# A change to a kernel

A Trainium2 kernel in Tile. Each change is traced through the code before it is run; then its result is given, and at the end why.

## The inputs

From the reference program:

~~~python
D_MODEL = 1024
BATCH = 1
SEQ = 512
DEPTH = 1
DEC_BATCH = 8
DEC_SEQ = 8
PAST_LEN = 4096
PAGE_SIZE = 128
P_DIM = 256
H_A = 4
DH_A = 64
E_A = 2 * DH_A
H_R = 4
K_R = 128
V_R = 128
HGRN_CHUNK = 32
Q_BLOCK = 128
N_GROUPS = 4
EXPERTS_PER_GROUP = 4
N_EXPERTS = N_GROUPS * EXPERTS_PER_GROUP
TOP_K = 2
D_EXPERT = 256
ROPE_THETA = 10000.0
EPS = 1e-6
NEG_INF = -1e30
ATT_WIDTH = H_A * E_A
REC_WIDTH = H_R * V_R
IN_WIDTHS = (2 * H_A * DH_A, 2 * H_A * DH_A, H_A * E_A, H_R * K_R, H_R * K_R, H_R * V_R, H_R * V_R, D_MODEL, D_MODEL)
D_IN = sum(IN_WIDTHS)
kernel_name = 'diffattn_hgrn2_hmoe_hybrid_step'
~~~

The reference program's inputs, by name, type and shape:

~~~text
x_prompt: float32 [1, 512, 1024]
x_sample: float32 [8, 8, 1024]
p_prompt: float32 [1, 1, 512, 256]
p_sample: float32 [1, 8, 8, 256]
cache_k: float32 [1, 320, 128, 4, 2, 64]
cache_v: float32 [1, 320, 128, 4, 128]
state_hgrn: float32 [1, 8, 4, 128, 128]
page_table: int32 [8, 32]
g_mix: float32 [1, 1024]
w_in: float32 [1, 1024, 5632]
lam: float32 [1, 4, 64]
g_subln: float32 [1, 128]
lb_param: float32 [2, 512]
g_rec: float32 [1, 128]
w_branch_a: float32 [1, 512, 1024]
w_branch_r: float32 [1, 512, 1024]
w_out: float32 [1, 1024, 1024]
g_ffn: float32 [1, 1024]
w_route_group: float32 [1, 1024, 4]
b_route_group: float32 [1, 4]
w_route_expert: float32 [1, 1024, 16]
b_route_expert: float32 [1, 16]
w_exp_gate: float32 [1, 16, 1024, 256]
w_exp_up: float32 [1, 16, 1024, 256]
w_exp_down: float32 [1, 16, 256, 1024]
g_ple: float32 [1, 1024]
w_ple_gate: float32 [1, 1024, 1024]
w_ple: float32 [1, 256, 1024]
g_final: float32 [1024]
~~~

## The kernel

This version passes the check below. Parts that the changes do not touch are left out, as marked.

~~~python
from collections import defaultdict
from contextlib import ExitStack
import numpy as np
import concourse.bass as bass
import concourse.tile as tile
from concourse import mybir
F32 = mybir.dt.float32
F32R = mybir.dt.float32r
BF = mybir.dt.bfloat16
I32 = mybir.dt.int32
AF = mybir.ActivationFunctionType
ALU = mybir.AluOpType
AX = mybir.AxisListType
PSUM = bass.MemoryType.PSUM
D = 1024
SEQ = 512
NB = 8
T = 8
# ... lines 19 to 23 left out
H = 4
# ... lines 25 to 29 left out
NE = 16
# ... lines 31 to 86 left out
NV = 5
VW = 1
KA = 4
KG = 5
# ... lines 91 to 110 stand in the diff
    base = {"q": 0, "k": 512, "v": 1024, "qr": 1536, "fr": 2048, "ir": 2560, "gr": 3072, "ga": 3584, "gg": 4608}
    order = [("q", h) for h in range(4)]
    gates = [("ga", m) for m in range(8)] + [("gg", m) for m in reversed(range(8))]
    for x in ORDER:
        if isinstance(x, int):
            order, gates = order + gates[:x], gates[x:]
        else:
            order += [("k", x[1]), ("v", x[1])] if x[0] == "kv" else [(w, x[1]) for w in ("fr", "qr", "ir", "gr")]
# ... lines 119 to 131 left out
def wkey(tl):
    return ("e", tl) if tl < NE else ("f", tl - NE)
def _horder():
    r = []
    for tl in range(NE + 2):
        k, b = wkey(tl), wkey(tl - 1)
        now = [(*k, q) for q in range(4)] if tl <= NE else []
        then = [(*b, q) for q in (4, 5)] if tl else []
        r += now[:2] + then[:1] + now[2:] + then[1:]
    return r + [("pg", k) for k in range(8)]
HORDER = _horder()
class Event:
    def __init__(self):
        self.t = None
class Lane:
    def __init__(self, gen, prio, t=0.0):
        self.gen, self.prio, self.t, self.wait, self.done, self.eng = gen, prio, t, None, Event(), None
def _free(ap):
    return int(np.prod(ap.shape[1:]))
class Engine:
    def __init__(self, k, eng, cost):
        self.k, self.eng, self.cost, self.clk, self.last = k, eng, cost, 0.0, None
    def __getattr__(self, name):
        f = getattr(self.eng, name)
        def g(*a, **kw):
            lane = self.k.lane
            if "dma" in name:
                out = kw.get("out", a[0] if a else None)
# ... lines 160 to 162 left out
            else:
                hop = 0.0 if lane.eng is None else (0.0 if self is self.k.pe else 0.06) if lane.eng is self else HOP
# ... lines 165 to 197 left out
class Kern:
    def __init__(self, tc, a, o):
# ... lines 200 to 203 left out
        nc.raw = r
# ... lines 205 to 210 left out
        self.lanes, self.lane = [], None
        self.cap, self.used, self.bufs = {}, {}, {}
        self.sure, self.held = {"qkv": 2, "attn": 5, "hgrn": 3}, 0
    def spawn(self, gen, prio):
        l = Lane(gen, prio, self.lane.t if self.lane else 0.0)
        self.lanes.append(l)
        return l.done
    def run_lanes(self, until=None):
        while self.lanes if until is None else any(e.t is None for e in until):
            ok = [l for l in self.lanes if self.can(l)]
            if not ok:
                raise RuntimeError(f"lanes stuck: {[(l.gen.__name__, l.wait) for l in self.lanes]} {self.used}")
            now = [l for l in ok if l.t <= self.pe.clk]
            if now:
                l = min(now, key=lambda x: x.prio)
            else:
                l = min(ok, key=lambda x: x.t)
                self.pe.clk = l.t
            self.lane = l
            try:
                w = next(l.gen)
                l.wait = w
            except StopIteration:
                l.done.t = l.t
                self.lanes.remove(l)
            self.lane = None
    def can(self, l):
        w = l.wait
        if w is None:
            return True
        if isinstance(w, Event):
            if w.t is None:
# ... lines 243 to 245 left out
            return True
        if callable(w):
            return w() is not None
        return self.used[w[0]] + (w[1]() if callable(w[1]) else w[1]) <= self.cap[w[0]]
# ... lines 250 to 258 stand in the diff
        ev.t = self.lane.t
    def free(self, tag, n=1):
        self.used[tag] -= n
        assert self.used[tag] >= 0
    def take(self, tag):
        self.used[tag] += 1
        assert self.used[tag] <= self.cap[tag], tag
    def pool(self, st, name, tags, **kw):
        p = st.enter_context(self.tc.tile_pool(name=name, bufs=1, **kw))
        for k, v in tags.items():
            self.cap[k], self.used[k], self.bufs[k] = v, 0, v
            self.pools[k] = p
    def tl(self, tag, shape, dt=F32):
        self.n += 1
        self.take(tag)
        return self.pools[tag].tile(list(shape), dt, name=f"{tag}_{self.n}", tag=tag, bufs=self.bufs[tag])
    def f(self, dt=F32, w=NT):
        return self.tl("F", [128, w], dt)
    def t(self, pool, shape, dt=F32, tag=None):
        self.n += 1
        return pool.tile(list(shape), dt, name=f"{tag}_{self.n}", tag=tag)
    def small(self, shape, dt=F32, tag="sm"):
        self.n += 1
        w = int(np.prod(shape[1:]))
        return (self.pQ if w > 32 else self.pS).tile(list(shape), dt, name=f"{tag}_{self.n}", tag=f"{tag}{w}", bufs=8 if tag == "sm" and w <= 16 else 4 if tag == "oh" else 1 if tag in ("al", "w", "wx", "d") else 2)
    def cb(self, k):
        o, n = COFF[k]
        return (self.constc if k in CC else self.constb)[:, o:o + n]
    def aside(self, f):
        t, eng = self.lane.t, self.lane.eng
        f()
        e, self.lane.t, self.lane.eng = self.lane.t + HOP2, t, eng
        return e
    def split(self, hi, lo, src):
        self.nc.scalar.copy(hi, src)
        self.nc.vector.tensor_tensor(lo, src, hi.bitcast(F32), op=ALU.subtract)
    def rstd(self, ss, n, shape):
# ... lines 296 to 298 left out
        x, ti, y, tm = (self.pS.tile(list(shape), d, name=f"{t}_{self.n}", tag=f"{t}{w}", bufs=4)
# ... lines 300 to 306 left out
        for _ in range(3):
# ... lines 308 to 335 left out
    def setup_rest(self):
# ... lines 337 to 371 left out
        hg = self.t(self.pK, [128, 1], F32, "hgrec")
# ... lines 373 to 375 left out
    def lane_start(self):
# ... lines 377 to 379 left out
        ones = self.t(self.pK, [128, 128], F32, "ones")
        nc.raw.vector.memset(ones, 1.0)
        nc.raw.scalar.activation(self.small([128, 1]), ones[:, 0:1], AF.Exp)
        self.ones = ones
        self.xh, self.xl = [], []
        xr, ar = [], []
# ... lines 386 to 394 left out
        self.constb = self.t(self.pK, [128, ncb], F32, "constb")
# ... lines 396 to 458 left out
    def issue_w(self, j):
        i, c = j // 2, slice(j % 2 * 512, j % 2 * 512 + 512)
        raw = self.tl("raw", [128, 512])
# ... lines 462 to 475 left out
    def lane_wsplit(self):
        for i in range(60):
            yield self.wrev[2 * i]
            kind, j = CHUNKS[i]
            if kind != "out" or j not in HYS:
                yield ("hi", 1)
                yield ("lo", 1)
                hi, lo = self.tl("hi", [128, 1024], F32R), self.tl("lo", [128, 1024], F32R)
            else:
                yield self.midev
                yield ("Hy", 2)
                hi, lo = self.tl("Hy", [128, 1024], F32R), self.tl("Hy", [128, 1024], F32R)
# ... lines 488 to 494 left out
    def in_proj(self, i):
# ... lines 496 to 499 left out
        hi, lo = (x.rearrange("p (k c) -> p k c", k=8) for x in self.wsp[c])
        z, late = None, []
        gate = IN_ORDER[i][0] in ("gg", "ga")
        for n in range(2):
            yield ("in", 1)
            ps = self.tl("in", [128, 512])
# ... lines 506 to 640 left out
    def lane_attn(self):
# ... lines 642 to 648 left out
        for h in range(4):
            yield self.hev[h]
            for qb in range(4):
# ... lines 652 to 661 left out
                for c in range(2):
                    s = s2[c]
                    nc.vector.tensor_tensor(s[:, n - 128:n], s[:, n - 128:n], self.cb("causal"), op=ALU.add)
                    mx = self.small([128, 1])
# ... lines 666 to 787 left out
    def lane_values(self):
        nc = self.nc
        acc = self.tl("acc", [128, 4, 128])
# ... lines 791 to 822 left out
    def finish_batch(self, b):
        nc = self.nc
        ob = self.ob[b]
        on = self.small([128, 128])
        bm = self.small([64, 128])
        sm, sl = self.sm[b % 3], self.sl[b % 3]
        xm, xt = self.xm, self.small([128, 32])
# ... lines 830 to 890 left out
        self.at = [self.t(self.pR, [128, 128], F32, f"at{i}") for i in range(2)]
# ... lines 892 to 896 left out
    def split_y(self, b, h):
        yield ("H", 1)
        hl = self.tl("H", [128, 2, NT], F32R)
        y = self.y[b, h]
        if b:
            self.split(hl[:, 0], hl[:, 1], y)
        else:
            self.split(hl[:, 0, :SEQ], hl[:, 1, :SEQ], y[:, :SEQ])
            self.split(hl[:, 0, SEQ:], hl[:, 1, SEQ:], self.yas[:, h])
        self.free("F")
        self.ysp[b, h] = hl
        self.set(self.yev[b, h])
    def branches(self):
# ... lines 910 to 913 left out
        for b in (1, 0):
            for m in range(8):
                i = CH_AT["br", (1 - b) * 4 + m // 2]
                yield self.wev[2 * i + 1]
                hi, lo = (x.rearrange("p (m k c) -> p m k c", m=2, k=4)[:, m % 2] for x in self.wsp[i])
                yield self.gev[b, m]
                g, gr = self.gt[b, m], self.gt[1, m]
                for n in range(2):
                    tag = "in" if self.midev.t is None else ("in", "in", "sc")[bank % 3]
                    bank += 1
                    yield (tag, 1)
                    ps = self.tl(tag, [128, 512])
                    for k in range(4):
                        yield self.yev[b, k]
                        yh, yl = self.ysp[b, k][:, 0], self.ysp[b, k][:, 1]
                        nc.tensor.matmul(ps[:, :HALF], hi[:, k], yh[:, sl[n]], start=k == 0, stop=False)
                        nc.tensor.matmul(ps[:, :HALF], hi[:, k], yl[:, sl[n]], start=False, stop=False)
                        nc.tensor.matmul(ps[:, :HALF], lo[:, k], yh[:, sl[n]], start=False, stop=k == 3)
                    self.aside(lambda: nc.vector.scalar_tensor_tensor(g[:, sl[n]], g[:, sl[n]], 1.0, ps[:, :HALF], op0=ALU.add, op1=ALU.mult))
                    self.free(tag)
                if m % 2:
                    self.free("hi")
                    self.free("lo")
                if b == 0:
# ... lines 938 to 944 stand in the diff
                    self.free("F", 2)
                    self.mg.append((h, l))
                    self.mgev[m].t = e
                self.set(self.brev[8 * (1 - b) + m])
            self.free("H", 4)
    def rows_setup(self):
        nc, a = self.nc, self.a
        W = self.tt
# ... lines 953 to 962 left out
        nc.vector.tensor_copy(cbf[:, 1], self.ones)
# ... lines 964 to 972 left out
    def grow_load(self, i, tag):
        g = self.tl(tag, [128, D])
        e = self.aside(lambda: (self.nc.gpsimd if i else self.nc.sync).dma_start(g, self.a["grows"][i:i + 1, :].to_broadcast([128, D])))
        self.grow[i] = g
        return e
    def lane_route(self, i):
        nc = self.nc
        t0, n = TOK[i]
        for j in range(2):
# ... lines 982 to 985 left out
            xs = x1[:n, j * 512:j * 512 + 512]
            hT = self.f(w=512)
            self.aside(lambda: nc.scalar.activation(hT[:n], xs, AF.Square, accum_out=self.ssq[:n, i, j:j + 1]))
            yield ("F", 1)
# ... lines 990 to 996 stand in the diff
            yield ("aux", 1)
            p = self.tl("aux", (128, 4, 128))
            for k in range(4):
                nc.tensor.transpose(p[:, k, :n], xs[:, k * 128:k * 128 + 128], self.cb("ident")[:n, :n])
            nc.scalar.copy(hT.rearrange("p (k t) -> p k t", k=4)[:, :, :n], p[:, :, :n])
            self.free("aux")
            if j:
                def rstd():
                    ss = self.ssq[:n, i, 0:1]
                    nc.vector.tensor_tensor(ss, ss, self.ssq[:n, i, 1:2], op=ALU.add)
                    self.rr[i] = yield from self.rstd(ss, D, [n, 1])
                er = self.spawn(rstd(), self.lane.prio)
# ... lines 1009 to 1021 left out
        self.set(self.lgev[i])
# ... lines 1023 to 1028 left out
        if self.routed == 5:
            for c, n, i in ((0, 128, 4), (512, 64, 1)):
                nc.gpsimd.dma_start(self.hf_d[c:c + i * n, D:].rearrange("(i p) c -> p i c", i=i), self.rc[:n, c // 128:c // 128 + i])
            self.free("H")
    def lane_mdma(self):
        yield self.plev
        for i, key in enumerate(HORDER):
            if i < NMR + 2:
                yield self.wrev[min(119, MPACE[0] + int(i * MPACE[1]))]
            if key == ("f", 0, 0):
                yield self.ovev
                self.expert(0)
            if key == ("e", 8, 0):
                yield self.pwev
                yield ("H", 1)
                self.plt = self.tl("H", [128, 2, NT])
                self.hres = 0
# ... lines 1046 to 1065 stand in the diff
            self.set(self.xgev[tl])
            self.lane.t -= 1.5
    def lane_further(self, j):
        self.expert(j)
        for q in range(6):
            yield from self.mload(("f", j, q))
    def run(self):
        tc, nc = self.tc, self.nc
        EV = lambda n: [Event() for _ in range(n)]
        self.pools = {}
        self.go, self.kvgo, self.rbev, self.qev, self.newev, self.slev, self.slev2, self.ovev, self.kvend = EV(9)
        self.xev, self.wrev, self.wev, self.zev, self.kev, self.vev = EV(8), EV(120), EV(120), EV(44), EV(128), EV(128)
        self.xev1, self.hev, self.accev, self.finev, self.ptev = EV(10), EV(4), EV(NB), EV(NB), EV(4 * NB)
        self.cbev, self.midev, self.setev, self.inev, self.gatego, self.outev, self.plev, self.gapev, self.pwev, self.growev = EV(10)
# ... lines 1080 to 1086 stand in the diff
        self.gsev, self.gev, self.gt = EV(44), {(b, m): Event() for b in range(2) for m in range(8)}, {}
        self.yev, self.ysp = {(b, h): Event() for b in range(2) for h in range(4)}, {}
        self.grow, self.x1, self.routed, self.rr = {}, [], 0, {}
        self.mrev, self.mwev = defaultdict(Event), defaultdict(Event)
        self.mraw, self.mw, self.xg, self.xs, self.hid, self.pw = {}, {}, {}, {}, {}, {}
        self.xgev, self.xsev, self.hidev = EV(NTL), EV(NTL), EV(NTL)
        tiles = list(range(NE + 1))
        with ExitStack() as ctx:
            self.ctx = ctx
            ctx.enter_context(tc.manual_schedule())
            one = lambda st, name, **k: st.enter_context(tc.tile_pool(name=name, bufs=1, **k))
            self.pK, self.pS = one(ctx, "pK"), one(ctx, "pS")
            dram = one(ctx, "dr", space=bass.MemoryType.DRAM)
            self.hf_d = dram.tile([NT, D + 2], F32, name="hf_d")
            self.g_d = dram.tile([44, 128, NT], F32, name="g_d")
            self.y_d = dram.tile([NTL * 128, D], F32, name="y_d")
            self.pool(ctx, "pH", {"H": 8}, side="right")
            self.c1 = ExitStack()
            self.pool(ctx, "psA", {"in": 2, "sc": 2, "acc": 1, "aux": 3}, space=PSUM)
            self.ca, ck = ExitStack(), ExitStack()
            self.pJ = one(self.ca, "pJ")
            self.pool(self.ca, "pA", {**CAPS, "raw": 3, "hi": 2, "lo": 2})
            self.pR, self.pQ = one(ck, "pR"), one(ck, "pQ")
            self.pool(ck, "pKV", {"K": NK, "V": NV, "P": 1, "pt": 2, "ob": 2, "raw2": 3, "S": 5})
            mid, gap, alls = [self.inev], [], []
            lanes = [(self.lane_start(), 0), (self.lane_wdma(), 0), (self.lane_kv(), 0), (self.lane_setup(), 0),
# ... lines 1113 to 1117 left out
            for k, (g, w) in enumerate(lanes):
                e = self.spawn(g, k)
                alls.append(e)
                if w:
                    (None, mid, gap)[w].append(e)
# ... lines 1123 to 1136 stand in the diff
    def lane_pv(self):
        nc = self.nc
        for h in range(4):
            ss = self.small([128, 4], F32, "pss")
            for qb in range(4):
# ... lines 1142 to 1153 left out
                self.used["p0"] -= 1
                nc.scalar.copy(pts[:, :n], pt[:, :qb + 1].rearrange("p k t -> p (k t)"))
# ... lines 1156 to 1161 left out
                def end():
                    scr = self.small([128, 128])
                    nc.scalar.copy(y[:, qb * 128:qb * 128 + 128], po)
# ... lines 1165 to 1174 left out
            r = yield from self.rstd(ss, E, [128, 4])
# ... lines 1176 to 1350 left out
    def lane_dispatch(self):
        nc, W = self.nc, self.tt
        V = nc.vector
        for e in self.lgev:
# ... lines 1355 to 1358 left out
        def argmax(v, oh, tag):
            m, eq, ix = W(tag, 5), W("eq", 5, 4), W("ix", 5)
            V.reduce_max(m, v, axis=AX.X)
            V.tensor_tensor(eq, v, bc(m[:, :, None], 5, 4), op=ALU.is_ge)
            V.scalar_tensor_tensor(eq, eq, -64.0, bc(self.io64[:, None, :], 5, 4), op0=ALU.mult, op1=ALU.add)
            V.tensor_reduce(ix, eq, axis=AX.X, op=ALU.min)
# ... lines 1365 to 1371 left out
        V.reduce_sum(ls, tmp, axis=AX.X)
# ... lines 1373 to 1384 left out
        V.tensor_tensor(mb, oh[:, 0], oh[:, 1], op=ALU.add)
        yield
        yield ("aux", 2)
        pr = self.tl("aux", (128, 5, 16))
# ... lines 1389 to 1394 stand in the diff
        V.reduce_sum(r, R.rearrange("p c i e -> p (c i) e"), axis=AX.X)
        yield
        s4, q, rr, q0 = W("s4", 10, 4), W("q", 10), W("rr", 10), W("q0", 10)
        V.tensor_tensor(s4, bc(self.thr[:, None, :], 10, 4), bc(r[:, :, None], 10, 4), op=ALU.is_le)
        V.reduce_sum(q, s4, axis=AX.X)
# ... lines 1400 to 1413 left out
                nc.tensor.matmul(pi, am[:, j], rhs[:, j].rearrange("p a e -> p (a e)"), start=j == 0, stop=j == 9)
        self.slots = self.t(self.pK, [128, NTL], I32, "slots")
        lo = W("lo", 16)
        V.tensor_copy(lo, pi[:, 0:16])
# ... lines 1418 to 1423 stand in the diff
            nc.tensor.matmul(pn, self.ones_b, mb[:, i], start=i == 0, stop=i == 4)
        cnt, nov, inc, ovb, z16 = (W(t, 16) for t in ("cnt", "nov", "inc", "ovb", "z16"))
        V.memset(z16, 1.0)
# ... lines 1427 to 1432 left out
        V.tensor_tensor(ovb, inc, nov, op=ALU.subtract)
# ... lines 1434 to 1442 left out
        V.reduce_sum(ef, ge, axis=AX.X)
# ... lines 1444 to 1446 left out
        self.set(self.ovev)
# ... lines 1448 to 1450 left out
        V.reduce_sum(ob, R.rearrange("p c i e -> p (c i) e"), axis=AX.X)
# ... lines 1452 to 1466 left out
        self.set(self.slev2)
        yield
        V.tensor_tensor(R.rearrange("p c i e -> p (c i) e"), ohf, bc(io16[:, None, :], 10, 16), op=ALU.mult)
        V.reduce_sum(ex, R.rearrange("p c i e -> p (c i) e"), axis=AX.X)
        V.scalar_tensor_tensor(x, ex, 16.0, o, op0=ALU.subtract, op1=ALU.subtract)
# ... lines 1472 to 1479 left out
        V.tensor_tensor(eg, lg[:, :, 0:4], bc(gm[:, :, None], 5, 4), op=ALU.subtract)
        V.tensor_tensor(d, v2, v1, op=ALU.subtract)
# ... lines 1482 to 1485 left out
        V.reduce_sum(se, eg, axis=AX.X)
        V.scalar_tensor_tensor(se, d, 1.0, se, op0=ALU.add, op1=ALU.mult)
        V.reciprocal(wt[:, :, 0], se)
        V.tensor_tensor(wt[:, :, 1], wt[:, :, 0], d, op=ALU.mult)
        self.wt = wt
        yield self.pwev
# ... lines 1492 to 1501 stand in the diff
        q = key[-1]
        src = a["w_pg" if pg else "w_gu" if q < 4 else "w_dn"]
        if pg:
            src = src[q]
        elif key[0] == "e":
            src = src[key[1], q % 4]
        else:
            src = src[bass.ds(self.fe[key[1]], 1), q % 4].rearrange("o p n -> (o p) n")
# ... lines 1510 to 1529 stand in the diff
            for c in range(2):
                nc.gpsimd.indirect_dma_start(out=y[c][:n], out_offset=None, in_=self.y_d,
# ... lines 1532 to 1538 stand in the diff
            for c in range(2):
                nc.vector.scalar_tensor_tensor(x[:n, s], ys[i][c][:n, s], self.wt[:n, i, c:c + 1], x[:n, s], op0=ALU.mult, op1=ALU.add)
            nc.scalar.activation(ys[i][1][:n, s], x[:n, s], AF.Square, accum_out=ss[i][:, h:h + 1])
        def turn(i, h):
            n = TOK[i][1]
            if h == 0:
                xs[i] = self.tl("xs", [128, 2, 8, 128], F32R)
# ... lines 1546 to 1549 left out
            nc.scalar.copy(xs[i][:, 0, 4 * h:4 * h + 4, :n], p[:, :, :n])
            return p
        def low(i, h, p):
            n, g = TOK[i][1], slice(4 * h, 4 * h + 4)
            nc.vector.tensor_tensor(xs[i][:, 1, g, :n], p[:, :, :n], xs[i][:, 0, g, :n].bitcast(F32), op=ALU.subtract)
            self.free("sc")
        def mul(i, j, k0, k1):
            n = TOK[i][1]
            if k0 == 0:
                ps[i, j] = self.tl("in", [128, 512])
            for k in range(k0, k1):
                wh, wl = (w[:, j * 512:j * 512 + 512] for w in self.mw["pg", k])
                for a, w, s, e in ((0, wh, k == 0, False), (0, wl, False, False), (1, wh, False, k == 7)):
                    nc.tensor.matmul(ps[i, j][:n], xs[i][:, a, k, :n], w, start=s, stop=e)
            if (j, k1) == (1, 8):
                self.free("xs")
        def factor(i):
# ... lines 1567 to 1569 left out
            r = yield from self.rstd(ss[i][:, 0:1], D, [n, 1])
            yield
            nc.vector.tensor_scalar(ss[i][:, 1:2], r, 0.5, None, op0=ALU.mult)
        def gate(i, j):
            n = TOK[i][1]
            nc.scalar.activation(ys[i][0][:n, half(j)], ps[i, j][:n], AF.Tanh, scale=ss[i][:, 1:2])
# ... lines 1576 to 1581 left out
        def last(i):
# ... lines 1583 to 1585 left out
            r2[i] = yield from self.rstd(ss[i][:, 2:3], D, [n, 1])
        def store(i):
            t0, n = TOK[i]
            th = ys[i][0]
            nc.vector.scalar_tensor_tensor(th[:n], self.x1[i][:n], r2[i], self.grow[1][:n], op0=ALU.mult, op1=ALU.mult)
            nc.sync.dma_start(self.o["y"][t0:t0 + n, :], th[:n])
        def mixed(gens, rest):
            gens, rest = list(gens), list(rest)
            while gens or rest:
                for g in list(gens):
# ... lines 1596 to 1599 left out
                if rest:
                    rest.pop(0)()
# ... lines 1602 to 1634 left out
    def further(self):
        nc, tc = self.nc, self.tc
        keep = self.lanes, dict(self.used)
        self.lanes, self.inner = [], True
        nov = nc.raw.values_load(self.ovx[0:1, MAXOV:MAXOV + 1], min_val=0, max_val=MAXOV)
        with ExitStack() as si:
            for j in range(1, MAXOV):
                si.enter_context(tc.If(nov > j))
                self.spawn(self.lane_further(j), 0)
                self.spawn(self.lane_mx([NE + j]), 1)
# ... lines 1645 to 1651 stand in the diff
            self.nc.vector.tensor_tensor(
                q[:, :, a].rearrange("p x (t c) -> p x t c", c=2),
                self.qrep.rearrange("p h d n -> p (h d) n")[:, :, b * T:b * T + T, None].to_broadcast([128, 8, T, 2]),
                self.cb("camask")[:, None, None, 2 * a:2 * a + 2].to_broadcast([128, 8, T, 2]), op=ALU.mult)
    def lane_zero(self):
# ... lines 1657 to 1661 left out
        nc.sync.dma_start(self.y_d[(NE + 1) * 128:, :].rearrange("(p j) (a n) -> p (j a) n", a=2, p=128),
                          z[:, None, :].to_broadcast([128, 2 * MAXOV - 2, 512]))
        self.free("G")
    def lane_x1(self):
        nc = self.nc
        yield self.yev[0, 3]
        for i, (t0, n) in enumerate(TOK):
            yield ("H", 1)
            x1 = self.tl("H", [128, D])
            self.x1ev[i].t = self.aside(lambda: nc.sync.dma_start(x1[:n], self.a["xtok"][t0:t0 + n, :]))
            self.x1.append(x1)
        yield ("H", 1)
        self.grow_load(0, "H")
        self.set(self.growev)
    def out_add(self, i, j, ps):
        n = TOK[i][1]
        xs = self.x1[i][:n, j * 512:j * 512 + 512]
        self.xev1[2 * i + j].t = self.aside(lambda: self.nc.vector.tensor_tensor(xs, xs, ps[:n], op=ALU.add))
    def out_mul(self, i, j, k, ps):
# ... lines 1681 to 1683 left out
        for m, w, st, sp in ((mh, wh, k == 0, False), (mh, wl, False, False), (ml, wh, False, k == 7)):
            self.nc.tensor.matmul(ps[:n], m[:, t0:t0 + n], w, start=st, stop=sp)
    def lane_out(self):
        yield self.midev
        tags = ("acc", "sc", "aux", "aux", "aux")
        ps = []
        for t in tags:
            yield (t, 1)
            ps.append(self.tl(t, [128, 512]))
        for c in range(4):
# ... lines 1694 to 1696 left out
            for i in range(5):
                for k in (2 * c, 2 * c + 1):
                    self.out_mul(i, 0, k, ps[i])
                if c == 3:
                    yield self.x1ev[i]
                    self.out_add(i, 0, ps[i])
                    self.free(tags[i])
                yield
            self.free("hi")
            self.free("lo")
        self.set(self.outev)
    def out_second(self):
# ... lines 1709 to 1716 left out
        ps = {}
# ... lines 1718 to 1720 left out
        for c in range(4, 4 + NE2):
            yield self.wev[2 * CH_AT["out", c] + 1]
            for i in range(5):
                if c == 4:
                    yield from bank(i)
                for k in (2 * c - 8, 2 * c - 7):
                    self.out_mul(i, 1, k, ps[i])
                yield
            drop(c)
        for i in range(5):
            if NE2 == 0:
                yield from bank(i)
            for c in range(4 + NE2, 8):
                yield self.wev[2 * CH_AT["out", c] + 1] if i == 0 else None
                for k in (2 * c - 8, 2 * c - 7):
                    self.out_mul(i, 1, k, ps[i])
            self.out_add(i, 1, ps[i])
# ... lines 1738 to 1741 left out
    def lane_ple(self):
        nc, a = self.nc, self.a
        yield self.midev
        raw = self.plw = [self.tl("mr", [128, D]) for _ in range(2)]
        rp = [self.tt(f"rp{k}", NT) for k in range(2)]
        for k in range(2):
            nc.sync.dma_start(raw[k], a["w_pl"][:, k])
            nc.sync.dma_start(rp[k], a["pT"][:, k])
        self.set(self.plev)
        yield self.xev1[PEV]
        for i in range(NPE):
            yield from self.ple_mul(i, raw, rp, "mr")
            self.mres -= 1
        self.set(self.pwev)
    def ple_mul(self, i, raw, rp, tag):
        nc, (t0, n) = self.nc, TOK[i]
        b = ("in", "sc")[i % 2]
        ps = []
        for j in range(2):
            yield (b, 1)
            p = self.tl(b, [128, 512])
            for k in range(2):
                yield
                nc.tensor.matmul(p[:n], rp[k][:, t0:t0 + n], raw[k][:, j * 512:j * 512 + 512], start=k == 0, stop=k == 1)
            ps.append(p)
        yield (tag, 1)
        o = self.pw[i] = self.tl(tag, [128, D])
        for j, p in enumerate(ps):
            self.aside(lambda: nc.scalar.copy(o[:n, j * 512:j * 512 + 512], p[:n]))
            self.free(b)
    def lane_yr(self):
        yield self.inev
        for h in range(4):
            yield self.yrev[h]
            yield from self.split_y(1, h)
    def lane_gap(self, waits):
# ... lines 1778 to 1821 stand in the diff
        def mt(t, g):
            if t >= nt:
                return
            tl = tiles[t]
            if g == 0:
                yield self.xgev[tl]
                yield ("xs", 1)
                xs[t] = self.tl("xs", [128, 2, 8, 128], F32R)
            yield ("sc", 1)
            p = self.tl("sc", (128, 4, 128))
            for k in range(4):
                c0 = (4 * g + k) * 128
# ... lines 1834 to 1843 stand in the diff
                yield ("in", 1)
                ps[t] = self.tl("in", [128, 512])
            w = yield from need(key)
            for k in range(2):
                wh, wl = (x[:, k * 512:k * 512 + 512] for x in w)
                x = xs[t][:, :, 2 * q + k]
                nc.tensor.matmul(ps[t], x[:, 0], wh, start=q + k == 0, stop=False)
                nc.tensor.matmul(ps[t], x[:, 0], wl, start=False, stop=False)
                nc.tensor.matmul(ps[t], x[:, 1], wh, start=False, stop=q + k == 4)
            drop(key)
# ... lines 1854 to 1859 stand in the diff
                nc.scalar.activation(h[:, 0], ps[t][:, :DE], AF.Tanh, scale=xr[t][:, 0:1])
                nc.vector.scalar_tensor_tensor(h[:, 0], h[:, 0], 1.0, ps[t][:, :DE], op0=ALU.add, op1=ALU.mult)
                nc.vector.scalar_tensor_tensor(h[:, 1], h[:, 0], xr[t][:, 1:2], ps[t][:, DE:], op0=ALU.mult, op1=ALU.mult)
            self.aside(f)
            self.free("in")
        def turn(t):
# ... lines 1866 to 1869 left out
            for k in range(2):
                nc.tensor.transpose(p[:, k], hid[t][:, 1, k * 128:k * 128 + 128], self.cb("ident"))
            yield ("hs", 1)
            h = hs[t] = self.tl("hs", [128, 2, 2, 128], F32R)
            self.aside(lambda: self.split(h[:, 0], h[:, 1], p))
            self.free("sc")
            self.free("hd")
        def dn(t, c):
            if t < 0:
                return
            tl = tiles[t]
# ... lines 1881 to 1889 stand in the diff
            p = self.tl(tag, [128, 512])
            for k in range(2):
                wh, wl = (x[:, k * 512:k * 512 + 512] for x in w)
                nc.tensor.matmul(p, hs[t][:, 0, k], wh, start=k == 0, stop=False)
                nc.tensor.matmul(p, hs[t][:, 0, k], wl, start=False, stop=False)
                nc.tensor.matmul(p, hs[t][:, 1, k], wh, start=False, stop=k == 1)
            drop(key)
            self.aside(lambda: nc.scalar.copy(y[t][:, c * 512:c * 512 + 512], p))
            self.free(tag)
# ... lines 1899 to 1905 stand in the diff
        for g in range(2):
            yield from mt(0, g)
        for t in range(nt):
            for o in STEP:
                yield from ops[o](t)
                yield
        yield from turn(nt - 1)
        for c in range(2):
            yield from sp()
            yield from dn(nt - 1, c)
        if not self.inner:
            while todo:
                yield from self.wsplit(todo.pop(0))
    def expert(self, j):
        self.fe[j] = self.nc.raw.values_load(self.ovx[0:1, j:j + 1], engines=[mybir.EngineType.SP], min_val=0, max_val=NE - 1)
def host(inputs):
# ... lines 1922 to 1925 left out
    xt = np.concatenate([x["x_prompt"].reshape(SEQ, D), x["x_sample"].reshape(NB * T, D)], 0)
    r["xtok"] = f(xt)
    r["xT"] = part(xt.T)
# ... lines 1929 to 1932 left out
    kc = x["cache_k"][0].reshape(-1, 64, 2, H, 2, 2, 32)
# ... lines 1934 to 1942 left out
    wr = np.concatenate([x["w_route_group"][0], x["w_route_expert"][0], np.zeros((D, 12), np.float32)], 1)
# ... lines 1944 to 1949 left out
    r["w_gu"] = f(gu.reshape(NE, 4, 2, 128, 512).transpose(0, 1, 3, 2, 4).reshape(NE, 4, 128, 1024))
    r["w_dn"] = f(x["w_exp_down"][0].reshape(NE, 2, 128, 2, 512).transpose(0, 3, 2, 1, 4).reshape(NE, 2, 128, 1024))
    r["w_pg"] = f(x["w_ple_gate"][0].reshape(8, 128, D))
# ... lines 1953 to 1956 left out
    r["constb"] = f(np.concatenate([CONST[k] for k in CB], 1))
    return r
OUTS = {"y": (NT, D), "k": (NT, 512), "v": (NT, 512), "sp": (128, 4, 128), "ss": (128, 4, NB, 128)}
# ... lines 1960 to 1977 left out
~~~

## The check

Each version is built for the chip and then run in the instruction-level simulator with its race detector on. The run must end, and the outputs must be finite and agree with the reference within bounds. A version can fail by a data race, a semaphore race, a deadlock, NaN or inf, wrong values, a read of memory that it has not written, or a refusal by the build. The simulator fills memory that was never written with NaN and refuses most reads of bytes that still belong to an earlier tile. Tile gives a tile its slot at its first write; tiles of one tag take their slots in the order in which the code first writes them, while other ready work may be reordered; a deadlock over slots is found when the kernel is built.

## Change 1, to the kernel above

~~~diff
--- before.py
+++ after.py
@@ -91,20 +91,18 @@
 NMR = 15
 NHY = 2
 NE2 = 1
-PT = ("X", "Xo", "mro")
+PT = ("mr", "mr", "mr")
 NPE = 2
 PEV = 9
-NMW = 10
+NMW = 12
 NY = 3
-YT = "Yo",
 MPACE = 98, 1
 HYS = 4, 7
-NMX = 0
-NX = 2
+NX = 3
+NWARM = 3, 4
 SWITCH = 0.0
 HOP, HOP2, DLAT = 0.2, 0.2, 2.0
 PA, PB = 0.066, 2050
-PLO = []
 STEP = "satsbxsmcssdsnhy"
 NG = 5
 def _in_cols():
@@ -250,9 +248,9 @@
     def pick(self, *tags, n=1):
         def f():
             for t in tags:
-                if (t[-1] == "o" if self.inner else t[-1] != "o" or self.fev.t is not None):
-                    if self.used.get(t, 0) + n <= self.cap.get(t, 0) - (0 if self.gapev.t is None else self.mres if t == "mr" else self.hres if t == "H" else 0):
-                        return t
+                r = 0 if self.gapev.t is None else self.mres if t == "mr" else self.hres if t == "H" else 0
+                if self.used.get(t, 0) + n <= self.cap.get(t, 0) - r:
+                    return t
             return None
         return f
     def set(self, ev):
@@ -938,7 +936,7 @@
                     yield ("F", 2)
                     h, l = self.f(F32R), self.f(F32R)
                     def merge():
-                        nc.gpsimd.tensor_tensor(g, g, gr, op=ALU.add)
+                        nc.vector.tensor_tensor(g, g, gr, op=ALU.add)
                         nc.scalar.activation(h, g, AF.Copy, scale=0.5)
                         nc.vector.scalar_tensor_tensor(l, g, 0.5, h.bitcast(F32), op0=ALU.mult, op1=ALU.subtract)
                     e = self.aside(merge)
@@ -990,7 +988,7 @@
             yield self.growev
             hg = self.f(w=512)
             def store():
-                nc.gpsimd.tensor_tensor(hg[:n], xs, self.grow[0][:n, j * 512:j * 512 + 512], op=ALU.mult)
+                nc.vector.tensor_tensor(hg[:n], xs, self.grow[0][:n, j * 512:j * 512 + 512], op=ALU.mult)
                 nc.gpsimd.dma_start(self.hf_d[t0:t0 + n, j * 512:j * 512 + 512], hg[:n])
             self.aside(store)
             self.free("F")
@@ -1046,20 +1044,28 @@
                 self.aside(lambda: self.nc.sync.dma_start(self.plt, self.a["pT"]))
             yield from self.mload(key)
     def lane_msplit(self, keys):
+        nc = self.nc
         yield self.gapev
         for key in keys:
-            yield from self.wsplit(key, True)
+            yield from self.wtake(key)
+            self.aside(lambda: nc.scalar.copy(self.mw[key][0], self.mraw[key][0]))
+        yield self.slev
+        for key in keys:
+            hi, lo = self.mw[key]
+            raw, tag = self.mraw[key]
+            self.aside(lambda: nc.vector.tensor_tensor(lo, raw, hi.bitcast(F32), op=ALU.subtract))
+            self.free(tag)
+            self.set(self.mwev[key])
+            yield
     def lane_mx(self, tiles):
         nc = self.nc
         yield self.gapev
         yield self.slev
         for tl in tiles:
-            if tl == NE:
+            if tl >= NE:
                 yield self.slev2
-            w = self.pick("X", "Xo")
-            yield w
-            tag = self.xt[tl] = w()
-            x = self.tl(tag, [128, D + 2])
+            yield ("X", 1)
+            x = self.tl("X", [128, D + 2])
             nc.gpsimd.indirect_dma_start(out=x, out_offset=None, in_=self.hf_d,
                                          in_offset=bass.IndirectOffsetOnAxis(ap=self.slots[:, tl:tl + 1], axis=0))
             self.xg[tl] = x
@@ -1080,7 +1086,7 @@
         self.mgev, self.brev, self.x1ev, self.yrev = EV(8), EV(16), EV(5), EV(4)
         self.fe = {}
         self.dispev, self.mres, self.hres, self.nbank = Event(), NPE, 1, 0
-        self.lgev, self.fev, self.inner, self.mwt, self.xt = EV(5), Event(), False, {}, {}
+        self.lgev, self.x0ev, self.inner, self.mwt = EV(5), Event(), False, {}
         self.qbd = {}
         self.pev, self.pc, self.hpev, self.hp, self.y = EV(16), [], EV(4), {}, {}
         self.wraw, self.wsp, self.z, self.ks, self.vs_ = [], [], {}, [], []
@@ -1123,14 +1129,13 @@
             alls.append(self.spawn(self.lane_mid(mid, ck), 8))
             alls.append(self.spawn(self.lane_gap(gap), 8))
             self.spawn(self.lane_mdma(), 0)
-            self.spawn(self.lane_msplit(HORDER[:NG]), 10)
+            self.spawn(self.lane_msplit(HORDER[:NG]), 1)
             self.spawn(self.lane_mx(tiles), 1)
-            self.run_lanes(alls + self.xgev[:1])
+            moe = self.spawn(self.lane_moe(tiles, HORDER[NG:]), 1)
+            self.spawn(self.lane_rest(moe), 0)
+            self.run_lanes()
             self.further()
-            for l in self.lanes:
-                l.prio = min(l.prio, 1)
-            moe = self.spawn(self.lane_moe(tiles, HORDER), 1)
-            self.spawn(self.lane_tail(moe), 0)
+            self.spawn(self.lane_tail(), 0)
             self.run_lanes()
     def more(self, n, who=None):
         return ("F", lambda: n + sum(v for k, v in self.sure.items() if k != who))
@@ -1389,6 +1394,7 @@
         nc.tensor.matmul(pr.rearrange("p i e -> p (i e)"), self.upper_b, mb.rearrange("p i e -> p (i e)"), start=True, stop=False, skip_group_check=True)
         for j in range(4):
             nc.tensor.matmul(pr[:, j + 1:], self.ones_b, bc(mb[:, j:j + 1], 4 - j, 16), start=False, stop=j == 3, skip_group_check=True)
+        self.warm(NWARM[0])
         R, r = W("R", 2, 5, 16), W("r", 10)
         V.tensor_tensor(R, oh, bc(pr[:, None], 2, 5, 16), op=ALU.mult)
         self.free("aux")
@@ -1418,6 +1424,8 @@
         V.scalar_tensor_tensor(self.slots[:, 0:16], pi[:, 16:32], 128.0, lo, op0=ALU.mult, op1=ALU.add)
         self.free("aux")
         self.set(self.slev)
+        self.warm(NWARM[1])
+        yield self.x0ev
         yield ("aux", 1)
         pn = self.tl("aux", (128, 16))
         for i in range(5):
@@ -1492,10 +1500,17 @@
         self.c1.close()
         self.pool(self.ctx, "pN", {"hd": 2, "hs": 2, "Yo": NY}, side="right")
         self.set(self.dispev)
+    def warm(self, n):
+        def f():
+            p = self.tl("acc", [128, 512])
+            for _ in range(n):
+                self.nc.tensor.matmul(p, self.ones, self.constb[:, :512], start=True, stop=True)
+            self.free("acc")
+        self.aside(f)
     def mload(self, key):
         a = self.a
         pg = key[0] == "pg"
-        w = self.pick(*(("mr", "mro") if pg else ("H", "mr", "mx", "mro") if self.gapev.t is not None else ("mr", "H")))
+        w = self.pick(*(("mr", "mro") if pg else ("H", "mr", "mro") if self.gapev.t is not None else ("mr", "H")))
         yield w
         tag = w()
         raw = self.tl(tag, [128, 1024])
@@ -1510,20 +1525,17 @@
         t = self.aside(lambda: self.nc.sync.dma_start(raw, src))
         self.mraw[key] = raw, tag
         self.mrev[key].t = t
-    def lane_tail(self, moe):
-        nc = self.nc
-        yield self.mwev["f", 0, 5]
-        yield self.mrev["pg", 0]
+    def lane_rest(self, moe):
         yield moe
         yield self.mwev["pg", 7]
         for i, t in zip(range(NPE, 5), PT):
             yield from self.ple_mul(i, self.plw, [self.plt[:, k] for k in range(2)], t)
         self.free("mr", 2)
-        k = min(10, NMR - 2 - max(0, 14 - NMW - NMX))
-        yield ("mr", k)
-        yield ("mro", 1)
-        yield ("X", 10 - k)
-        rt = ["mr"] * k + ["X"] * (10 - k)
+    def lane_tail(self):
+        nc = self.nc
+        room = {t: self.cap[t] - self.used[t] for t in ("mr", "mro", "X", "mw")}
+        rt = [t for t in room for _ in range(room[t])][:10]
+        yield None
         ys, ss, xs, ps, r2 = [], [], {}, {}, {}
         for i, (t0, n) in enumerate(TOK):
             y = [self.tl(t, [128, D]) for t in rt[2 * i:2 * i + 2]]
@@ -1532,7 +1544,7 @@
                                              in_offset=bass.IndirectOffsetOnAxis(ap=self.rows[:n, c * 5 + i:c * 5 + i + 1], axis=0))
             ys.append(y)
             ss.append(self.small([128, 4], F32, f"s4{i}_")[:n])
-        self.grow_load(1, "mro")
+        self.grow_load(1, "H")
         half = lambda h: slice(h * 512, h * 512 + 512)
         def add(i, h):
             n, x, s = TOK[i][1], self.x1[i], half(h)
@@ -1645,7 +1657,7 @@
                 self.spawn(self.lane_moe([NE + j], [("f", j, q) for q in (0, 1, 2, 3, 4, 5)]), 2)
                 self.run_lanes()
         assert self.used == keep[1]
-        self.lanes, self.inner, self.fev.t = keep[0], False, 0.0
+        self.lanes, self.inner = keep[0], False
     def query(self, b):
         q = self.qbd[b] = self.t(self.pQ, [128, 8, 2, 16], F32, f"qbd{b % 2}")
         for a in range(2):
@@ -1778,44 +1790,44 @@
         for w in waits:
             yield w
         self.ca.close()
-        self.pool(self.ctx, "pXg", {"X": NX, "Xo": 1, "mro": 2})
-        self.pool(self.ctx, "pM", {"mw": NMW, "mwo": 2, "mx": NMX, "xs": 2})
+        self.pool(self.ctx, "pXg", {"X": NX, "mro": 2})
+        self.pool(self.ctx, "pM", {"mw": NMW, "xs": 2})
         self.set(self.gapev)
-    def wsplit(self, key, pool=False):
-        nc = self.nc
+    def wtake(self, key):
         yield self.mrev[key]
-        pg = key[0] == "pg"
-        w = self.pick("mw", "mwo", *(("mx", "mr") if pg else ()), n=2)
+        w = self.wroom(key)
         yield w
         tag = self.mwt[key] = w()
-        hi, lo = self.mw[key] = [self.tl(tag, [128, 1024], F32R) for _ in range(2)]
+        self.mw[key] = [self.tl(tag, [128, 1024], F32R) for _ in range(2)]
+    def wroom(self, key):
+        return self.pick("Yo" if self.inner else "mw", *(("mr",) if key[0] == "pg" else ()), n=2)
+    def wsplit(self, key):
+        nc = self.nc
+        yield from self.wtake(key)
+        hi, lo = self.mw[key]
         raw, tag = self.mraw[key]
         def split():
-            if pg:
+            if key[0] == "pg":
                 g = self.smalls[:, SM["g_ple"][0] + key[1]:][:, 0:1]
                 nc.scalar.activation(hi, raw, AF.Copy, scale=g)
                 nc.vector.scalar_tensor_tensor(lo, raw, g, hi.bitcast(F32), op0=ALU.mult, op1=ALU.subtract)
             else:
-                nc.scalar.copy(hi, raw)
-                (nc.gpsimd if pool else nc.vector).tensor_tensor(lo, raw, hi.bitcast(F32), op=ALU.subtract)
-        if self.dispev.t is None:
-            split()
-        else:
-            self.aside(split)
+                self.split(hi, lo, raw)
+        self.aside(split)
         self.free(tag)
         self.set(self.mwev[key])
     def lane_moe(self, tiles, keys):
         nc = self.nc
         nt = len(tiles)
-        todo = [k for k in keys if k not in self.mw]
-        xs, xr, ps, hid, hs, y, yt, count = {}, {}, {}, {}, {}, {}, {}, [0]
+        todo = list(keys)
+        xs, xr, ps, hid, hs, y = {}, {}, {}, {}, {}, {}
         def sp():
-            if todo and self.mrev[todo[0]].t is not None and self.pick("mw", "mwo", *(("mx", "mr") if todo[0][0] == "pg" else ()), n=2)() is not None:
-                count[0] += 1
-                yield from self.wsplit(todo.pop(0), count[0] % 6 in PLO)
+            if todo and self.mrev[todo[0]].t is not None and self.wroom(todo[0])() is not None:
+                yield from self.wsplit(todo.pop(0))
         def need(key):
             while key in todo:
                 yield from self.wsplit(todo.pop(0))
+            yield self.mwev[key]
             return self.mw[key]
         def drop(key):
             self.free(self.mwt[key], 2)
@@ -1834,10 +1846,12 @@
                 nc.tensor.transpose(p[:, k], self.xg[tl][:, c0:c0 + 128], self.cb("ident"))
             self.aside(lambda: self.split(xs[t][:, 0, 4 * g:4 * g + 4], xs[t][:, 1, 4 * g:4 * g + 4], p))
             self.free("sc")
+            if t == 0 and g and not self.inner:
+                self.set(self.x0ev)
             if g:
                 xr[t] = self.small([128, 2], F32, "xr")
                 self.aside(lambda: nc.gpsimd.tensor_copy(xr[t], self.xg[tl][:, D:]))
-                self.free(self.xt[tl])
+                self.free("X")
         def gu(t, q):
             key = (*wkey(tiles[t]), q)
             if q == 0:
@@ -1854,6 +1868,7 @@
             if q == 3:
                 self.free("xs")
         def act(t):
+            yield self.dispev
             yield ("hd", 1)
             h = hid[t] = self.tl("hd", [128, 2, DE])
             def f():
@@ -1881,9 +1896,8 @@
             key = (*wkey(tl), 4 + c)
             w = yield from need(key)
             if c == 0:
-                yt[t] = "Yo" if self.inner else YT[t % len(YT)]
-                yield (yt[t], 1)
-                y[t] = self.tl(yt[t], [128, D])
+                yield ("Yo", 1)
+                y[t] = self.tl("Yo", [128, D])
             self.nbank += 1
             tag = "aux" if self.nbank % 4 else "acc"
             yield (tag, 1)
@@ -1899,7 +1913,7 @@
             if c:
                 self.free("hs")
                 self.aside(lambda: nc.sync.dma_start(self.y_d[tl * 128:tl * 128 + 128, :], y[t]))
-                self.free(yt.pop(t))
+                self.free("Yo")
         ops = {"a": lambda t: gu(t, 0), "b": lambda t: gu(t, 1), "c": lambda t: gu(t, 2), "d": lambda t: gu(t, 3),
                "x": lambda t: mt(t + 1, 0), "y": lambda t: mt(t + 1, 1), "h": act, "t": lambda t: turn(t - 1),
                "m": lambda t: dn(t - 1, 0), "n": lambda t: dn(t - 1, 1), "s": lambda t: sp()}
~~~

### Trace

1. Hunks in order.
- Constants: `PT` all "mr", `NMW` 12, `NX` 3, `NWARM` new; `YT` users, `NMX`, `PLO` gone.
- `pick`: the "o" rule goes; the mr/H reserves stay.
- `merge`, `store`: one op each moves from GpSimd to VectorE.
- `lane_msplit`: all hi copies first, lo after `slev`. `lane_mx`: tag "X" only.
- `run`: `lane_moe` and the new `lane_rest` run before `further()`.
- Dispatch: `warm` twice on bank "acc", then `yield self.x0ev`.
- `mload` loses "mx". `lane_tail` computes its tags from free room; grow goes to "H".
- Gap pools: X 3, mro 2, mw 12, xs 2. `wsplit` is divided into `wtake`/`wroom`; the inner run uses "Yo".
- `mt` sets `x0ev`; `act` waits for `dispev`; y always takes "Yo".

2. Space. Before: X 2 + Xo 1 + mro 2, and mw 10 + mwo 2 + mx 0. After: X 3 + mro 2, and mw 12. Tile sizes match, so the sum is unchanged.

3. VectorE ops. `g`, `gr`, `hg`, `xs` and the grow tile are SBUF fp32 tiles, legal on VectorE. The `hf_d` DMA on GpSimd reads `hg` through a tracked tile, which supplies the wait.

4. Does `x0ev` form a cycle? Dispatch sets `slev`, then waits for `x0ev`. `lane_mx` needs `gapev` and `slev`, then sets `xgev[0]`. `mt(0,0)` and `mt(0,1)` need `xgev[0]`, one "xs" and one "sc" at a time, with `self.free("sc")` before any further yield. Neither needs `ovev`, `slev2` or `dispev`. The setter is `if t == 0 and g and not self.inner`. The path is acyclic.

5. Does `act` waiting for `dispev` form one? Tile 0's gu holds one "in" bank until `act`. Dispatch waits for `pwev` before `dispev`, and `ple_mul(0)` takes both "in" banks. Had gu taken one first, this would lock. But `lane_ple` waits for `xev1[9]`, which also precedes the last routing tile, and hence all `lgev` and `slev`; moe's first "in" comes after `slev`, a gather and eight transposes. So ple claims its banks far earlier.

6. Could ple sit on those banks for want of an "mr" slot? `lane_msplit` now frees raws after `slev` instead of right after `gapev`. With mr full (2 plw + 13 raws), ple waits with both "in" held. Nothing printed on the way to `slev` takes "in"; dispatch uses "aux". After `slev`, msplit frees the first five raws, loaded first and so in mr. `mload` must keep 2 free (`self.mres`), while ple's `("mr", 1)` has no reserve. Ple gets its slots, then two "sc", and sets `pwev`.

7. Slots of mw. `HORDER[:5]` is e0 q0..q3 and e1 q0: ten of twelve. hi0..hi4 are written first, then lo0..lo4; sp may add (e,1,1), making twelve. If gu(0,0) drops a pair and sp writes another before lo4, that write or lo4 waits on matmuls that already follow lo0 in the code. No wait points forward.

8. FIFO of weights. For tile t, STEP consumes a, b, m, c, d, n: e_t 0, e_t 1, e_{t-1} 4, e_t 2, e_t 3, e_{t-1} 5. `_horder` emits `now[:2] + then[:1] + now[2:] + then[1:]`, the same order. First trip: e0 0..3 come from msplit and `yield self.mwev[key]` makes need wait for lo. Middle trip: six pairs held, each drop admits the next key. Running ahead never starves a needed key.

9. Last trip and pg. At tile 16, mw holds f0 0, f0 1, e15 4, f0 2, f0 3, e15 5. After a, sp takes f0 4; after b, f0 5. m and c free two pairs: pg0, pg1. d frees one: pg2. After n, pg3 enters, then pg4 after f0 4 and pg5 after f0 5. mw then has six pg pairs, and pg6, pg7 use four mr slots. mr is 2 plw + 2 pw + 4 = 8 of 15; `lane_rest` adds three pw (11) and frees two, leaving 9. It completes.

10. Tail room: mr 6, mro 2, X 3, mw 0 gives 11, and ten are taken. "H" holds x1 5 and plt 1; grow is the seventh of 8, so `take`'s assertion holds. If more pg pairs stood in mr, mw would have as many more free.

11. Inner run with Yo 3. wtake takes two; each gu drops them before the next take. For dn(0,0) the pair plus y is 3. Drop leaves 1; sp takes key 5: 3 again. `wroom` refuses a second run-ahead. First writes go hi4, lo4, y, hi5, lo5; hi5 waits for matmuls before it. mload uses free H/mr/mro and frees after splitting, so `assert self.used == keep[1]` can hold. Outer lanes are exhausted by `run_lanes()` before.

12. `warm`. "acc" is taken without a yield. `lane_out` frees it at c == 3 before routing ends; dn uses it only after `act`, so after `dispev`. `ones` [128,128] and `constb[:, :512]` are fp32 SBUF operands; the output is 512 fp32, one 2 KiB bank, which the Trainium skill's PSUM page sets as the limit per matmul. start=True overwrites, and the result is never read. The width `ncb` and `out_second`'s bank tags stand on left-out lines.

13. `xr` has two buffers: xr[t+1] is made in op "y", after `act(t)` in op "h". `lane_mx` still waits for `slev2` for tile 16 and now also for further tiles, whose gather reads a column of `slots`.

14. Weighing: the riskiest new accesses are the early moe lane's bank and slot claims around `dispev`; ple's earlier `xev1[9]` start and the `mres` reserve close them. Every slot count traced closes, some exactly. A remaining chance lies in a deadlock from lane timing, or in the unseen `ncb`. The forecast is a pass.

Verdict before the run: it passes the check (chance of passing: 77 in 100).

### Result

The version deadlocked.

~~~text
DeadlockException: Deadlock detected!
Tile H_1992_11494 (needed by I-11483, BassTileConditionalBlock from kernel.py::1652) is waiting for a slot of tag 'H' of pool 'pH' (bufs=8); only 5 of that tag's slots are held (by H_1262_8424, H_1263_8426, H_1264_8428, H_1265_8430, H_1331_8826), but this control-flow block can't start until as many are free as its body uses.
If the tiles on a line above must be live at the same time, raise bufs= for their tag or give some of them another tag.
  line 1988, in kernel: with tile.TileContext(nc) as tc:
~~~

## Trying a fix

The message says that the conditional block needs a slot of tag "H" for `H_1992_11494`; five of its eight are held, so three are free, yet the block demands as many as its body uses before it may start. The holders are likely the five `x1` tiles, which `lane_tail` reads only after `further()`. The removed rule in `pick` confined the inner run to tags ending in "o". Without it, `mload` under `self.inner` takes "H" first, then "mr", where `pw` and pg tiles also live on into the tail. The lane count `used` admits each load singly and cannot see the block's entry demand. The inner loads need a tag with no tile live across the block: "mro", empty once the outer splits end. "X" and "Yo" are likewise free then, so `mload` is the place.

~~~diff
--- before.py
+++ after.py
@@ -1511,5 +1511,5 @@
         a = self.a
         pg = key[0] == "pg"
-        w = self.pick(*(("mr", "mro") if pg else ("H", "mr", "mro") if self.gapev.t is not None else ("mr", "H")))
+        w = self.pick(*(("mro",) if self.inner else ("mr", "mro") if pg else ("H", "mr", "mro") if self.gapev.t is not None else ("mr", "H")))
         yield w
         tag = w()
~~~

The body then takes neither "H" nor "mr", so tiles that live on into `lane_tail` no longer block its entry. Its raws share two "mro" slots, loaded in the order q 0 to 5 in which `lane_moe` consumes them, each freed after its split. No space total changes. The remaining risk is the three "Yo" slots for weights and y inside the block, or a fault after it that the deadlock hid; a pass is likely. Chance of passing: 82 in 100.

The patched version passed the check.

The run confirms that the build completes and the check passes once the inner loads use "mro" alone; the patched version was not run on a chip. The patch cures the fault for the check and gives up the wider choice of load slots inside the block. "Confined the inner run to tags ending in "o"" is too wide: the rule bound calls of `pick`, while "xs" and "hd" were taken directly.

## Why change 1 failed

The rule that decides the case comes from the message: here the control-flow block starts only when as many slots of tag "H" are free as its body uses. Inside `tc.manual_schedule()`, as here, where the block keeps its place in the written order, a tile that is read after the block cannot give up its slot to let the block start.

Before the change, two conditions in `pick` protected these lines. Inside the block only tags ending in "o" qualified, so `mload` could reach only "mro". Outside it, those tags were closed to `pick` until `fev` was set, which happened at the end of `further()`.

On a chip. The build stops while the instructions are being ordered, so no program exists and nothing reaches a chip.

The trace in hindsight. Step 1 notes "the "o" rule goes", and no later step asks what the rule protected. Step 11 is the one that visits the block. It says "mload uses free H/mr/mro and frees after splitting, so `assert self.used == keep[1]` can hold", which tests Kern's running count and not Tile's condition at the block's entry.

The printed code showed the danger. The removed condition tied `self.inner` to a separate set of tags (`Xo`, `mro`, `mwo`), and `mload` put "H" first. Step 10 found `x1` in five "H" slots, kept for the tail, but tested only that the tail's grow tile is the seventh of 8, and not the block between.

Step 14 puts the riskiest claims around `dispev` and forecasts a pass, and both are wrong. It named a possible "deadlock from lane timing"; the reported wait is for slots at the block's entry. Step 11's account of "Yo" is not what failed: the patched version keeps those lines and passes.

To carry over. When a change lets code inside a Tile `If` draw from a tag whose tiles stay live across the block, check how many slots the whole body uses against those free at its entry, rather than the peak a hand-kept counter allows. A removed rule that reserved tags for the block deserves its own step.
